# A change to a kernel

A Trainium2 kernel in raw Bass. Each change is traced through the code before it is run; then its result is given, and at the end why.

## The inputs

From the reference program:

~~~python
D_MODEL = 1024
BATCH = 1
SEQ = 256
DEPTH = 2
MLA_HEADS = 4
QK_NOPE_DIM = 128
QK_ROPE_DIM = 64
QK_HEAD_DIM = QK_NOPE_DIM + QK_ROPE_DIM
V_HEAD_DIM = 128
Q_LORA_RANK = 256
KV_LORA_RANK = 128
ROPE_THETA = 10000.0
SB_HEADS = 4
SB_HEAD_DIM = 128
D_FF = 2816
CONV_WIDTH = 3
BLOCK_Q = 128
SUB = 16
N_SUB = BLOCK_Q // SUB
EPS = 1e-6
N_MOD = 6
MLA_WIDTH = MLA_HEADS * V_HEAD_DIM
SB_WIDTH = SB_HEADS * SB_HEAD_DIM
IN_SPLITS = (Q_LORA_RANK, KV_LORA_RANK, QK_ROPE_DIM, SB_WIDTH, SB_WIDTH, SB_WIDTH, D_MODEL, D_MODEL)
D_IN = sum(IN_SPLITS)
IN_SPLIT_POINTS = [sum(IN_SPLITS[:i + 1]) for i in range(len(IN_SPLITS) - 1)]
GRID_W = 64
CTX_LEN = 256
HEAD_DIM = 64
N_HEADS_A = 8
N_KV_A = 2
N_HEADS_B = 8
N_KV_B = 2
BRANCH_WIDTH = 512
CONV_K = 3
WINDOW = 128
Q_BLOCK = 128
N_BRANCH = 3
N_EXPERTS = 16
EXPERT_HIDDEN = 1024
CAPACITY_FACTOR = 2
ROPE_BASE = 10000.0
NEG_INF = -1e30
KV_A = N_KV_A * HEAD_DIM
KV_B = N_KV_B * HEAD_DIM
KV_END = 2 * KV_A + 2 * KV_B
def setup_inputs(seed=0):
    out = dict(first_inputs(seed))
    for name, value in second_inputs(seed + 1).items():
        if name != "x":
            out[name + "_2"] = value
    return out
def setup_inputs(seed=0):
    import zlib
    import numpy as np
    out = dict(_drawn_inputs(seed))
    spreads = {}
    factors = {'g_norm1': 7.918,
     'b_in': 6.365,
     'g_q_lat': 8.0,
     'g_kv_lat': 8.0,
     'g_q_head': 8.0,
     'g_k_head': 8.0,
     'g_norm2': 5.15,
     'b_conv': 5.183,
     'ctx_2': 2.939,
     'g_mix_2': 5.053,
     'g_ffn_2': 17.013,
     'qg_a_2': 38.721,
     'kg_a_2': 37.868,
     'qg_b_2': 50.464,
     'kg_b_2': 58.255,
     'sink_b_2': 8.0}
    for name, (base, spread) in spreads.items():
        noise = np.random.default_rng([zlib.crc32(name.encode()), seed]).standard_normal(out[name].shape)
        drawn = base * np.exp(spread * noise) if base else spread * noise
        out[name] = __import__('jax').numpy.asarray(drawn.astype(out[name].dtype))
    for name, factor in factors.items():
        out[name] = (out[name] * factor).astype(out[name].dtype)
    return out
~~~

## The kernel

This version passes the check below. Parts that the changes do not touch are left out, as marked.

~~~python
from contextlib import ExitStack
import numpy as np
import concourse.bass as bass
from concourse import mybir
F32 = mybir.dt.float32
I32 = mybir.dt.int32
U32 = mybir.dt.uint32
ALU = mybir.AluOpType
ACT = mybir.ActivationFunctionType
AX = mybir.AxisListType.X
P = 128
T = 256
D = 1024
KT = D // P
SLOTS = 6
CH = 4096
EPS = 1e-6
FF = 2816
FT = FF // P
# ... lines 20 to 31 left out
def each(name, n):
    return [(name, i) for i in range(n)]
def shares(phase, site, t=0):
    def part(name, i, js, streams):
        return [(name, 4 * i + j, s) for j in js for s in streams]
    def run(name, tiles, streams):
# ... lines 38 to 44 stand in the diff
        if site == "second":
            return part("own", 7, range(4), (0,))
        if site == "heads":
            return part("own", 8 + t, range(4), (0,))
        c = t // 2
        if site == "up" and c < 2:
            return part("own", 10 + c, half, (0,))
        if site == "up" and c < 10:
            return part("next", c // 2 - 1, (2 * (c % 2) + t % 2,), (0,) if phase == "b0" else (0, 1))
        return []
    both = (0, 1) if phase == "d0" else (0,)
    if site == "a":
        return run("own", (16 + t,), both)
    if phase == "d0":
        if site == "b":
            return run("own", (24 + t,), both)
        if site == "c":
            return run("own", (36 + t,), both)
        return (run("own", range(33, 36), both) if t == 0 else []) + run("next", range(4 * t, 4 * t + 4), both)
    if site == "b":
        return run("own", range(24 + 2 * t, 26 + 2 * t) if t < 6 else (), both)
    if site == "c":
        return run("own", range(36 + 2 * t, 38 + 2 * t) if t < 6 else (), both)
    return []
# ... lines 69 to 123 left out
    return [("htok", 2 * tok) for tok in range(2 if layer else 4)]
def last_turns(layer):
    return [("htok", 2 * tok + 1) for tok in range(2 if layer else 4)]
def plan(phase):
# ... lines 128 to 134 stand in the diff
        out += each("br", 4) + [x for t in range(4, KT) for x in (("gates", t), ("br", t))]
        out += each("out", KT) + [("ss2", 0), ("up", 0), ("upv", 0)] + each("up", FT)[1:]
        out += [("ssx", 0)] * (phase == "b1") + each("down", KT)
    elif phase in ("d0", "d1"):
        layer = int(phase[1])
        out = [("ss1", 0)] + [("ssx", 0)] * layer + dense_jobs(layer) + branch_jobs("b", phase)
# ... lines 141 to 144 left out
    else:
# ... lines 146 to 149 left out
        for e in range(1, GROUP):
            out += [("eg", e), ("eu", e)]
            out += [("cols", 0)] + each("bc", 1 if phase[1] == "1" else 2) if g == 0 and e == 1 else []
            out += [("eh", e - 1), ("ey", e - 1)]
        out += [("eh", GROUP - 1), ("ey", GROUP - 1)] + (each("xs", KT) if g < GROUPS - 1 else [])
        out += each("scat", 2 * KT if phase == "e03" else KT)
        return each("pad", -len(out) % 8) + out
# ... lines 157 to 169 stand in the diff
    if phase[0] == "d":
        nexts = each("next", 4) if phase == "d0" else []
        return [("kv", 0), ("qa", 0), ("qb", 0), ("gatea", 0), ("own", 4), ("wa", 0), ("own", 5), ("gatea", 1), ("gateb", 0),
                ("own", 6), ("wb", 0), ("own", 7), ("gateb", 1), ("own", 8), ("conv", 0), ("conv", 1)] + nexts[:1] + \
            [("conv", 2)] + nexts[1:] + [("gatec", 0), ("wc", 0), ("own", 9), ("own", 10), ("gatec", 1), ("own", 11),
# ... lines 175 to 183 left out
NUMBER = {ph: {x: j for j, x in enumerate(PLANS[ph])} for ph in PHASES}
CONST = {}
ROUND = 12582912.0
TWO_PI = (6.28125, 0.0019350051879882812, 3.019916e-07)
PER = {
# ... lines 189 to 195 stand in the diff
    "b1": {
        "raw_ready": 8, "sq_ready": 18, "norm_log": 3, "root_ready": 6, "h_ready": 24, "act_step": 11,
        "log_ready": 1, "sb_ready": 4, "probs_ready": 8, "conv_ready": 22, "gate_ready": 22, "first_gate": 1,
        "gain_ready": 1, "up_ready": 1, "sum_ready": 2, "h_scaled": 24, "dve_step": 93, "softplus_ready": 1,
# ... lines 200 to 236 left out
NC_FIRST = CONST["window"][0]
NC_BOTH = CONST["rowhalf"][0]
NC_SECOND = NC_BOTH + NC_COLS - NC_FIRST
NC_ROOM = NC_FIRST + 1536
# ... lines 241 to 251 left out
class Book:
    def __init__(self, nc, ctx, per):
        self.nc, self.ctx, self.per = nc, ctx, per
        self.signals, self.engine, self.loop, self.seen, self.totals = [], None, None, {}, {}
    def semaphore(self, name):
        s = Signal(self, name)
        self.signals.append(s)
        return s
# ... lines 260 to 277 left out
class Signal:
    def __init__(self, book, name):
        self.book, self.name = book, name
        self.sem = book.ctx.enter_context(book.nc.semaphore(name))
        self.base = self.taken = self.made = self.all = 0
    def inc(self):
        self.made += 1
        self.all += 1
        return self.sem, 1
    def take(self, n=1):
        self.taken += n
        return self.sem, self.base + self.taken
    def skip(self, n=1):
        self.taken += n
class Rings:
    def __init__(self, nc, ctx):
        self.banks = [ctx.enter_context(nc.psum_tensor(f"bank{b}", [P, 512], F32)) for b in range(8)]
        self.full_sem = [ctx.enter_context(nc.semaphore(f"bank{b}_full")) for b in range(8)]
        self.free_sem = [ctx.enter_context(nc.semaphore(f"bank{b}_free")) for b in range(8)]
        self.slot_full = [ctx.enter_context(nc.semaphore(f"slot{s}_full")) for s in range(SLOTS)]
        self.slot_used = [ctx.enter_context(nc.semaphore(f"slot{s}_used")) for s in range(SLOTS)]
    def phase(self, name):
        self.name = name
        self.job0 = self.chunk0 = 0
        for ph in PHASES[:PHASES.index(name)]:
            self.job0 += len(PLANS[ph]) // 8
            self.chunk0 += CHUNKS[ph]
# ... lines 305 to 307 left out
    def bank(self, job, i=0):
        return self.banks[NUMBER[self.name][job, i] % 8]
    def full(self, job, i=0):
        b, n = self.use(job, i)
        return self.full_sem[b], n
    def free(self, job, i=0):
        b, n = self.use(job, i)
        return self.free_sem[b], n
    def filled(self, job, i=0):
        return self.full_sem[NUMBER[self.name][job, i] % 8], 1
# ... lines 318 to 323 stand in the diff
    def evac(self, job, i=0):
        b, n = self.use(job, i)
        return self.free_sem[b], n + 1
def two_stacks(nc, weights, held, const, par1, par2, c_rows, x_cols, positions, out, per):
    ctx = ExitStack()
    with ctx:
        def sb(name, shape, dt=F32):
            return ctx.enter_context(nc.sbuf_tensor(name, shape, dt))
        book = Book(nc, ctx, per)
        R = Rings(nc, ctx)
        ring = sb("ring", [P, SLOTS, CH])
        cst = sb("cst", [P, NC_ROOM])
# ... lines 336 to 338 left out
        mod_next = sb("mod_next", [P, 48, 2])
        mod = sb("mod", [P, 48, 2])
        gains = sb("gains", [P, KT, 2])
        small = sb("small", [P, 48])
        one1 = sb("one1", [1, P])
        X = sb("X", [P, KT, 2 * T])
# ... lines 345 to 353 left out
        ident, ones, block64 = const_of("ident"), const_of("ones"), const_of("block64")
# ... lines 355 to 367 left out
        def q1(L, name, j=0, w=1):
            at, _ = PAR1[name]
            return pars1[:, L, at + j:at + j + w]
# ... lines 371 to 373 left out
        def area(at, *shape):
            n = int(np.prod(shape))
            assert at + n <= WORK, (at, shape)
            a = work[:, at:at + n]
            if len(shape) == 2:
                a = a.rearrange("p (a b) -> p a b", a=shape[0])
            if len(shape) == 3:
                a = a.rearrange("p (a b c) -> p a b c", a=shape[0], b=shape[1])
            return a
        qf, kf = area(0, 6, T), area(1536, 6, T)
        sq = area(3072, 11, T)
        ms, rs = area(5888, 6, T), area(7424, 6, T)
        sp = area(8960, H1, 384)
        zm = area(10496, H1, 384)
        qsb, ksb = area(12032, H1, T), area(13056, H1, T)
        vmla = area(14080, 2, 512)
        krw, lat = h[:, 0, T:2 * T], h[:, 1:4, T:2 * T]
        latsq = h[:, 4:7, T:2 * T]
        vsb = X[:, 0:4, T:2 * T]
# ... lines 393 to 395 left out
        merged1 = area(8960, KT, T)
        sig1, tmp1 = area(11008, 2, 512), area(12032, 2, 512)
        hid = area(0, FT, T)
        conv1, sg1 = area(5632, 3, 512), area(7168, 2, T)
# ... lines 400 to 406 stand in the diff
        vt2 = area(2048, 4, 256)
        qf2, qb2 = area(3072, 4, 512), area(5120, 4, 512)
        y2 = {"a": qf2, "b": qb2, "c": area(0, 4, 512)}
        y2_first = {**y2, "c": area(3072, 4, 512)}
# ... lines 411 to 465 left out
        def blocks_of(places):
# ... lines 467 to 472 left out
            assert len(out) == CH // 512
            return out
        def weight_mix(n):
            at = (11264, 12800, 11264, 5120, 11264, 5120, 11264)[n]
# ... lines 477 to 494 stand in the diff
        held_in = [ctx.enter_context(nc.semaphore(f"held{n}_in")) for n in range(len(HELD_ALL))]
        vrow = room[:, 512:1536].rearrange("p (a b) -> p a b", a=2)
        posi = area(1280, T).bitcast(I32)
        csig = area(12032, 6, 512)
        craw = area(8960, 3 * D)[0:1]
        ang = area(0, 5, T)
        block = ctx.enter_context(nc.Block())
        @block.sync
# ... lines 503 to 519 stand in the diff
                        sp_.wait_ge(R.slot_used[s], i)
                        sp_.dma_start(ring[:, s, :], weights[bass.ds(i * SLOTS + s, 1)].rearrange("a p c -> (a p) c"))\
                           .then_inc(R.slot_full[s], 16)
            def single(c, arrived):
                s = c % SLOTS
                sp_.wait_ge(R.slot_used[s], c // SLOTS)
                if arrived is None:
                    sp_.dma_start(ring[:, s, :], weights[c]).then_inc(R.slot_full[s], 16)
                    return
                for j in range(4):
                    cols = slice(j * D, (j + 1) * D)
                    sp_.dma_start(ring[:, s, cols], weights[c, :, cols]).then_inc(arrived[j] if j < 3 else R.slot_full[s], 16)
# ... lines 532 to 541 left out
            for a, b in ((0, 4), (4, 7), (7, 8)):
                sp_.wait_ge(*R.evac("scat", b - 1))
                sp_.dma_start(out[:, a:b], X[:, a:b, 0:T]).then_inc(out_done, 16)
            sp_.wait_ge(out_done, 48)
        @block.gpsimd
        def _(pool):
# ... lines 548 to 551 left out
            pool.wait_ge(*R.evac("lat", 3))
# ... lines 553 to 556 left out
            pool.dma_start(X[:, :, T:2 * T], x_cols[:, 1]).then_inc(second_in, 16)
            pool.dma_start(cst[:, NC_BOTH:NC_SECOND], const[:, NC_FIRST:NC_COLS]).then_inc(second_in, 16)
# ... lines 559 to 598 left out
        def _(pe):
            book.start("PE")
            used = []
            def mm(o, l, r, start, stop, signal=None, turn=False):
                ins = nc.tensor.matmul(o, l, r, start=start, stop=stop, is_transpose=True) if turn else \
                    nc.tensor.matmul(o, l, r, start=start, stop=stop)
                if signal is not None:
                    ins.then_inc(*signal)
                elif used:
                    ins.then_inc(R.slot_used[used.pop(0) % SLOTS], 1)
            def product(job, i, groups):
                pe.wait_ge(*R.free(job, i))
                last = len(groups) - 1
                for g, (cols, terms) in enumerate(groups):
                    for n, (l, r) in enumerate(terms):
                        end = n == len(terms) - 1
                        mm(cols, l, r, n == 0, end, R.filled(job, i) if end and g == last else None)
            def turned(job, i, pieces):
                pe.wait_ge(*R.free(job, i))
# ... lines 618 to 621 left out
            def tile_of(c, k, j, w=512):
                return ring[:, c % SLOTS, k * w + j * P:k * w + (j + 1) * P]
            def sumsq(job, nt, each=1):
                pe.wait_ge(*R.free(job))
                bank = R.bank(job)
                for k in range(KT):
                    if k % each == 0:
                        pe.wait_ge(*tile_squared.take())
# ... lines 630 to 633 left out
            def from_h(job, i, c, j, nt, streams=0):
                pe.wait_ge(*R.free(job, i))
                bank = R.bank(job, i)
                for k in range(KT):
                    if streams:
                        pe.wait_ge(*h_ready.take(streams))
                    mm(bank[:, 0:nt], tile_of(c, k, j), h[:, k, 0:nt], k == 0, k == KT - 1,
                       R.filled(job, i) if k == KT - 1 else None)
            def from_raw(job, i, c, j, ready=None):
                pe.wait_ge(*R.free(job, i))
                for k in range(KT):
                    if ready:
# ... lines 646 to 673 stand in the diff
                    if i == 0:
                        pe.wait_ge(*R.evac("ksb", 3))
                    product("z", i, [(R.bank("z", i)[:, 0:T], [(ksb[:, i, 0:P], qsb[:, i, :])]),
                                     (R.bank("z", i)[:, T:384], [(ksb[:, i, P:T], qsb[:, i, P:T])])])
                pe.wait_ge(*R.loaded(low))
# ... lines 679 to 689 left out
                def head_squares(job, s0, rope):
                    for m in range(2):
                        pe.wait_ge(*R.free(job, m))
# ... lines 693 to 703 left out
                pe.wait_ge(*R.loaded(vs))
# ... lines 705 to 708 left out
                pe.wait_ge(*softplus_ready.take())
                for i in range(H1):
                    bank = R.bank("cum", i)
                    pe.wait_ge(*R.free("cum", i))
# ... lines 713 to 718 left out
                def both_gates(t):
                    cm, cs = R.chunk("gm", t // 4), R.chunk("gs", t // 4)
                    if t % 4 == 0:
                        pe.wait_ge(*R.loaded(cm))
                        pe.wait_ge(*R.loaded(cs))
# ... lines 724 to 729 left out
                for i in range(H1):
                    pe.wait_ge(*sb_ready.take())
                    bank = R.bank("sb_v", i)
                    if i == 0:
                        pe.wait_ge(*R.evac("vsb", 1))
                    pe.wait_ge(*R.free("sb_v", i))
# ... lines 736 to 738 left out
                def two_scores(i0):
                    for i in range(i0, i0 + 4):
                        hd, qt = divmod(i, 2)
                        n = (qt + 1) * P
                        pe.wait_ge(*R.free("s", i))
# ... lines 744 to 771 left out
                wm, ws = R.chunk("wm"), R.chunk("ws")
# ... lines 773 to 849 left out
            def dense(layer):
# ... lines 851 to 974 left out
                for s in range(nt // T):
                    rows = slice(32 * s, 32 * s + 16)
# ... lines 977 to 1010 left out
            def gate_pair(b, t):
# ... lines 1012 to 1019 left out
                first = n == 0
# ... lines 1021 to 1058 left out
            def experts(layer, g):
# ... lines 1060 to 1150 left out
                if last and layer == 0:
# ... lines 1152 to 1154 left out
                    def squares_of(s, tiles):
                        R.phase("d1")
                        job = ("ss1", "ssx")[s]
                        for t in tiles:
                            if t == 0:
                                pe.wait_ge(*R.free(job))
                            pe.wait_ge(*tile_squared.take())
# ... lines 1162 to 1182 left out
            pe.wait_ge(*one_ready.take())
# ... lines 1184 to 1200 left out
        def _(act):
# ... lines 1202 to 1209 left out
            def settle(ins):
                ins.then_inc(*act_step.inc())
                act.wait_ge(*act_step.take())
            def squares(job, nt, signal, tiles=range(KT)):
                for t in tiles:
                    act.wait_ge(*R.evac(job, t))
                    A(h[:, t, 0:nt], X[:, t, 0:nt], ACT.Square).then_inc(*signal.inc())
            def squares_few(layer, nt, tiles):
                room = few[layer].shape[1]
                for t in tiles:
                    act.wait_ge(*R.evac("out", t))
                    if t == room or t > room + 1:
                        act.wait_ge(*square_added.take())
                    A(few[layer][:, t % room, 0:nt], X[:, t, 0:nt], ACT.Square).then_inc(*sq_ready.inc())
            def squares_raw(job, tile0, signal, ready):
                for t in range(KT):
                    act.wait_ge(*R.evac(job, t))
                    A(h[:, t, 0:T], X[:, t, 0:T], ACT.Square).then_inc(*signal.inc())
                    if t == 0:
                        act.wait_ge(*gain_ready.take())
                        A(raw[:, :, T:T + 1], mod[:, tile0:tile0 + KT, 0:1], ACT.Copy)
                    A(raw[:, t, 0:T], X[:, t, 0:T], ACT.Identity, scale=gains[:, t, 0:1]).then_inc(*ready.inc())
            def norm_root(job, r, t):
                act.wait_ge(*R.full(job))
                A(r, R.bank(job)[:, 0:r.shape[1]], ACT.Ln, bias=const_of("eps"), scale=1.0 / D).then_inc(*norm_log.inc())
                act.wait_ge(*norm_log.take())
                settle(A(r, r, ACT.Exp, scale=-0.5))
                A(t, r, ACT.Square).then_inc(*root_ready.inc())
            def root(m, r, t):
                settle(A(r, m, ACT.Ln))
                settle(A(r, r, ACT.Exp, scale=-0.5))
                A(t, r, ACT.Square).then_inc(*root_ready.inc())
            def shifts(tile0, streams):
                for k in range(KT):
                    for s in streams:
                        act.wait_ge(*h_scaled.take())
# ... lines 1246 to 1259 stand in the diff
                    A(latsq[:, j] if j < 3 else sq[:, 10], bank, ACT.Square, bias=q1(L, "b_lat", j)).then_inc(*R.freed("lat", j))
                for job, to in (("qsb", qsb), ("ksb", ksb)):
                    for j in range(4):
                        act.wait_ge(*R.full(job, j))
                        A(to[:, j], R.bank(job, j)[:, 0:T], ACT.Identity, bias=q1(L, "b_" + job, j)).then_inc(*R.freed(job, j))
                    if job == "qsb":
                        act.wait_ge(*R.evac("sslat"))
                        root(ms[:, 0:2], rs[:, 0:2], sq[:, 0:2])
                if L == 0:
                    for n in range(2):
                        act.wait_ge(*angle_ready.take())
                        A(trig[:, n], ang[:, 1 + n], ACT.Sin).then_inc(*angles_done.inc())
# ... lines 1272 to 1275 left out
                A(sp[:, :, :], sp[:, :, :], ACT.Ln, bias=1.0).then_inc(*log_ready.inc())
                for j in range(10):
# ... lines 1278 to 1281 left out
                    A(sq[:, s], bank, ACT.Square).then_inc(*R.freed(job, i))
# ... lines 1283 to 1288 left out
                def both_gates(t):
# ... lines 1290 to 1294 left out
                    A(sig1[:, t % 2, T:512], bank[:, T:512], func, bias=q1(L, "b_gs", t)).then_inc(*R.freed("gates", t))
                act.wait_ge(*sb_ready.take(H1))
                both_gates(0)
                for i in range(H1):
                    act.wait_ge(*R.full("sb_v", i))
                    A(ysb[:, i], R.bank("sb_v", i)[:, 0:T], ACT.Copy).then_inc(*R.freed("sb_v", i))
                for job, i in mla_heads():
                    if job == "gates":
                        if i == 1:
                            both_gates(i)
                        elif i == 2:
# ... lines 1306 to 1308 left out
                            A(sig1[:, :, :], sig1[:, :, :], ACT.Sigmoid).then_inc(*first_gate.inc())
                    elif job == "s":
                        n, u = (i % 2 + 1) * P, i % 4
                        act.wait_ge(*top_ready.take())
                        A(sc1[:, u, 0:n], sc1[:, u, 0:n], ACT.Exp, bias=small[:, 4 + u:5 + u],
                          accum_out=small[:, 8 + u:9 + u]).then_inc(*probs_ready.inc())
                    elif job == "turn":
                        act.wait_ge(*R.full("turn", i))
                        A(pt1[:, i % 2], R.bank("turn", i)[:, 0:384], ACT.Copy).then_inc(*R.freed("turn", i))
                    else:
                        act.wait_ge(*R.full("mla_v", i))
                        A(ymla[:, i], R.bank("mla_v", i)[:, 0:T], ACT.Copy).then_inc(*R.freed("mla_v", i))
# ... lines 1321 to 1327 left out
                for p in range(FT + 1):
                    if p < FT:
                        act.wait_ge(*(R.full("up", p) if p else up_ready.take()))
# ... lines 1331 to 1333 left out
                        for half in range(2):
                            i = half * FT + p
                            ins = A(cv[:, half * T:(half + 1) * T], up_of(p, half), ACT.Identity,
                                    scale=q1(L, "cw", 2 * 2 * FT + i), bias=q1(L, "cb", i))
# ... lines 1338 to 1527 left out
        def _(dve):
            book.start("DVE")
            TS, TT, STT = nc.vector.tensor_scalar, nc.vector.tensor_tensor, nc.vector.scalar_tensor_tensor
            def settle(ins):
                ins.then_inc(*dve_step.inc())
                dve.wait_ge(*dve_step.take())
            def wide(a, n=2):
                return a.unsqueeze(1).to_broadcast([P, n, a.shape[1]])
            def modulate(jobs, junk, front=None):
                for n, (name, t, s) in enumerate(jobs):
                    c = R.chunk(name, t // 4)
                    if n == 0 and front is not None:
                        dve.wait_ge(front, 16)
                    elif n == 0 or jobs[n - 1][1] // 4 != t // 4:
                        dve.wait_ge(*R.loaded(c))
                    row = crow[:, 0] if R.name in ("a0", "b0") or R.name == "b1" and name == "own" else crow[:, 1 + s]
                    to = mod_next if name == "next" else mod
                    tile = ring[:, c % SLOTS, (t % 4) * D:(t % 4 + 1) * D]
                    first = n + 1 < len(jobs) and jobs[n + 1][1] == t
                    ins = STT(junk[:, :] if first else tile, tile, 1.0, row, ALU.mult, ALU.mult, accum_out=to[:, t, s:s + 1])
                    if first:
                        ins.then_inc(*product_done.inc())
                    elif n and jobs[n - 1][1] == t:
                        dve.wait_ge(*product_done.take())
                    if (n == len(jobs) - 1 or jobs[n + 1][1] // 4 != t // 4) and t % 4 == 3:
                        ins.then_inc(R.slot_used[c % SLOTS], 1)
            def biased(b_ada, t0, n):
                settle(TT(mod[:, t0:t0 + n], mod[:, t0:t0 + n], b_ada[:, t0:t0 + n].unsqueeze(2).to_broadcast([P, n, 2]), ALU.add))
            def modulation(b_ada, g, signal=dve_step):
                settle(TT(mod[:, 0:16], mod_next[:, 0:16], b_ada[:, 0:16].unsqueeze(2).to_broadcast([P, 16, 2]), ALU.add))
                gain(g, 8, signal)
            def gain(g, tile0, signal=dve_step):
                settle_to(STT(gains[:, :, :], mod[:, tile0:tile0 + 8], 1.0, g.unsqueeze(2).to_broadcast([P, KT, 2]), ALU.add, ALU.mult), signal)
# ... lines 1561 to 1592 left out
            def add_square(k, nt, ready):
                if k >= 0:
                    dve.wait_ge(*sq_ready.take())
                if k >= 1:
                    dense = R.name[0] == "d"
                    own = few[int(R.name[1])] if dense else h
# ... lines 1599 to 1615 left out
            def first_stack(L):
                if L:
                    norm("ss1", ms[:, 0], rs[:, 0], sq[:, 0], (0,))
                    for j in range(2):
                        dve.wait_ge(*R.full("lat", j))
                        TT(shifted[:, j:j + 1], R.bank("lat", j)[:, T:T + 1], q1(L, "b_lat", j), ALU.add)
                        TT(lat[:, j], R.bank("lat", j)[:, 0:T], rs[:, 0], ALU.mult).then_inc(*R.freed("lat", j))
# ... lines 1623 to 1625 left out
                dve.wait_ge(*R.full("sslat"))
                mean(ms[:, 0], R.bank("sslat")[:, 0:T], 256, "sslat")
                mean(ms[:, 1], R.bank("sslat")[:, T:512], 128, "sslat").then_inc(*R.freed("sslat"))
                dve.wait_ge(*R.evac("sslat"))
# ... lines 1630 to 1633 left out
                for i in range(H1):
                    dve.wait_ge(*R.full("z", i))
                    STT(zm[:, i], R.bank("z", i)[:, 0:384], SC_SB, const_of("past"), ALU.mult, ALU.add).then_inc(*R.freed("z", i))
                dve.wait_ge(*R.evac("z", H1 - 1))
                if L == 0:
                    dve.wait_ge(*angles_done.take(2))
                    settle(TS(trig[:, 1], trig[:, 1], const_of("sign"), None, ALU.mult))
                modulate(shares(R.name, "second"), spent)
                dve.wait_ge(*log_ready.take())
                STT(sp[:, :, :], zm[:, :, :], 0.0, sp[:, :, :], ALU.max, ALU.add).then_inc(*softplus_ready.inc())
# ... lines 1644 to 1661 left out
                for i in range(2):
                    dve.wait_ge(*R.full("vsb", i))
                    TT(X[:, 2 * i:2 * i + 2, T:2 * T], R.bank("vsb", i)[:, :].rearrange("p (a b) -> p a b", a=2),
                       vrow[:, L].rearrange("p (a b) -> p a b", a=2), ALU.add).then_inc(*R.freed("vsb", i))
# ... lines 1666 to 1678 left out
                def scores(i):
# ... lines 1680 to 1682 left out
                    STT(sc1[:, u, 0:n], R.bank("s", i)[:, 0:n], SC_MLA, mask, ALU.mult, ALU.add).then_inc(*R.freed("s", i))
                    dve.wait_ge(*R.evac("s", i))
                    settle(nc.vector.tensor_reduce(small[:, u:u + 1], sc1[:, u, 0:n], AX, ALU.max))
                    TS(small[:, 4 + u:5 + u], small[:, u:u + 1], -1.0, None, ALU.mult).then_inc(*top_ready.inc())
                def normed(i):
# ... lines 1688 to 1690 left out
                    TS(sc1[:, u, 0:n], sc1[:, u, 0:n], small[:, 12 + u:13 + u], None, ALU.mult).then_inc(*probs_normed.inc())
# ... lines 1692 to 1698 left out
                for t in range(KT):
                    dve.wait_ge(*R.full("br", t))
                    if t == 0:
                        dve.wait_ge(*first_gate.take())
                    elif t >= 2:
                        dve.wait_ge(*R.evac("gates", t))
# ... lines 1705 to 1710 stand in the diff
                norm("ss2", ms[:, 0], rs[:, 0], ms[:, 2], (0,))
                firsts = [R.bank(job) for job in ("up", "upv")]
                for n, job in enumerate(("up", "upv")):
                    dve.wait_ge(*R.full(job))
                    nc.vector.tensor_copy(shifted[:, n:n + 1], firsts[n][:, T:T + 1])
# ... lines 1716 to 1748 left out
                if L:
                    dve.wait_ge(second_in, 48)
                    modulation(q2(0, "b_ada", 0, 48), q2(0, "g1", 0, 8))
                    dve.wait_ge(*sq_ready.take(2))
# ... lines 1753 to 1765 left out
            def dense(layer):
# ... lines 1767 to 1883 left out
                rows = 32 * (nt // T) - 16
# ... lines 1885 to 1949 left out
            def settle_to(ins, signal):
                ins.then_inc(*signal.inc())
                dve.wait_ge(*signal.take())
# ... lines 1953 to 1972 left out
            def mix_weights(n):
# ... lines 1974 to 1981 left out
                TT(s4, a12, s2, ALU.subtract).then_inc(*weights_mixed.inc())
            def gate_pair(n, share, nt):
# ... lines 1984 to 1986 left out
                dve.wait_ge(*base_kept.take())
# ... lines 1988 to 1999 left out
                dve.wait_ge(*gates_open.take())
# ... lines 2001 to 2057 left out
            nc.vector.memset(one1[:, :], 1.0).then_inc(*one_ready.inc())
            nc.vector.memset(mod_next[:, :, :], 0.0)
            settle(nc.vector.memset(mod[:, :, :], 0.0))
            R.phase("a0")
            def rows(js):
                for j in js:
                    dve.wait_ge(*c_ready.take())
# ... lines 2065 to 2070 stand in the diff
                modulate(jobs[2:], spent)
            rows((0, 1))
# ... lines 2073 to 2079 stand in the diff
            for L in range(2):
# ... lines 2081 to 2097 stand in the diff
                R.phase(f"d{layer}")
                dense(layer)
                for g in range(GROUPS):
                    R.phase(PASSES[layer][g])
                    experts(layer, g)
# ... lines 2103 to 2114 left out
def chunks_of(i, stack, l):
    out = {}
    def put(name, a):
        out.update({(name, n): c for n, c in enumerate(a)})
    if stack == 1:
        w = i["w_in"][l]
        put("lat", chunked(np.concatenate([w[:, 0:448], w[:, 384:448]], 1), 512))
        for name, a in (("qsb", 448), ("ksb", 960), ("vsb", 1472)):
            put(name, chunked(w[:, a:a + 512], 512))
        uq = i["w_uq"][l].reshape(256, 4, 192)
        uq = np.concatenate([uq[:, :, :128].reshape(256, 512), uq[:, :, 128:].reshape(256, 256)], 1)
        ukv = i["w_ukv"][l].reshape(128, 4, 2, 128).transpose(0, 2, 1, 3).reshape(128, 1024)
        put("low", padded(np.concatenate([chunked(uq, 768), chunked(ukv, 1024)], 2)))
        put("gm", chunked(w[:, 1984:3008], 512))
        put("gs", chunked(w[:, 3008:4032], 512))
        put("wm", chunked(i["w_branch_mla"][l], 1024))
        put("ws", chunked(i["w_branch_sb"][l], 1024))
        put("out", chunked(i["w_out"][l], 512))
        put("up", chunked(i["w_up"][l].reshape(D, 2, 11, 256).transpose(0, 2, 1, 3).reshape(D, 2 * FF), 512))
        put("down", np.concatenate([padded(chunked(i["w_down"][l][a:a + 1024, half:half + 512], 512))
                                    for half in (0, 512) for a in range(0, FF, 1024)]))
        return out
    w, wb = i["w_in_2"][l], i["w_branch_2"][l]
    put("kv", chunked(w[:, 0:512], 512))
    put("qa", chunked(w[:, 512:1024], 512))
    put("qb", chunked(w[:, 1024:1536], 512))
    put("conv", chunked(w[:, 1536:3072].reshape(D, 3, 4, 128)[:, [1, 2, 0]].transpose(0, 2, 1, 3).reshape(D, 1536), 512))
    for n, b in enumerate("abc"):
        put("gate" + b, chunked(w[:, 3072 + n * 1024:3072 + (n + 1) * 1024], 512))
        put("w" + b, chunked(wb[n], 1024))
    put("out", chunked(i["w_out_2"][l], 512))
# ... lines 2146 to 2152 stand in the diff
            here = 2 * (stack - 1) + l
            named.update({("own", n): c for n, c in enumerate(ada[here])})
            named.update({("next", n): c for n, c in enumerate(ada[here + 1])} if here < 3 else {})
            out.append(np.stack([named[x] for x in CHUNK_PLANS[phase]]))
# ... lines 2157 to 2165 left out
def params(i):
    f = feature_cols
    b = i["b_in"]
    lat = np.concatenate([b[:, 0:448], b[:, 384:448]], 1)
    heads = lambda g: np.concatenate([f(g[:, :128]), f(np.concatenate([g[:, 128:], g[:, 128:]], 1))], -1)
# ... lines 2171 to 2180 left out
def kernel(**inputs):
# ... lines 2182 to 2185 left out
    streamed, kept = stream(i)
# ... lines 2187 to 2200 left out
~~~

## The check

Each version is built for the chip and then run in the instruction-level simulator with its race detector on. The run must end, and the outputs must be finite and agree with the reference within bounds. A version can fail by a data race, a semaphore race, a deadlock, NaN or inf, wrong values, a read of memory that it has not written, or a refusal by the build. The simulator fills memory that was never written with NaN and refuses most reads of bytes that still belong to an earlier tile. The race detector takes semaphore waits and drains, with what follows from them, as order. Queue order serves between TensorE's matmuls and transposes, except in the row-tile case below; on another engine it does not order a compute instruction's write after an earlier compute instruction's read, whatever the distance. It also counts as data races, when nothing orders them, two engines on one PSUM bank and 32-partition quadrant, reads included; two matmuls from different row tiles of one tiling mode into one bank and quadrant; and two Pool instructions in which different Q7 cores both read or both write the same 16 partitions, the cores being counted from each operand's start partition. A wait on an engine's compute instruction covers its earlier compute instructions. Most reads of SBUF or PSUM bytes last written under another tensor's name are refused, padding included.

## Change 1, to the kernel above

~~~diff
--- before.py
+++ after.py
@@ -38,7 +38,10 @@
         return [(name, j, s) for j in tiles for s in streams]
     half = (0, 1) if t % 2 == 0 else (2, 3)
     if phase == "a0":
-        return [x for i in range(4) for x in part("next", i, range(4), (0,))]
+        return [x for i in (2, 3, 0, 1) for x in part("next", i, range(4), (0,))]
+    if phase == "b0" and site in ("first", "second", "heads", "branches"):
+        chunks = {"first": (4, 5), "second": (6,), "heads": (7 + t,), "branches": (9,) if t == 3 else ()}[site]
+        return [x for i in chunks for x in part("own", i, range(4), (0,))]
     if phase[0] == "b":
         if site == "first":
             return [x for i in range(4, 7) for x in part("own", i, range(4), (0,))]
@@ -128,7 +131,9 @@
     if phase == "a0":
         return each("row", 6) + each("pad", 2)
     if phase[0] == "b":
-        out = [("ss1", 0)] + each("lat", 4) + each("qsb", 4) + [("sslat", 0)] + each("ksb", 4) + each("z", 4)
+        out = [("ss1", 0)] + each("lat", 4)
+        out += [("shrow", 0), ("qsb", 0), ("shcol", 0)] + each("qsb", 4)[1:] if phase == "b0" else each("qsb", 4)
+        out += [("sslat", 0)] + each("ksb", 4) + each("z", 4)
         out += each("q", 6) + each("k", 4) + each("vmla", 2) + each("ssq", 2) + each("ssk", 2) + each("vsb", 2)
         out += each("cum", 4) + [("swap", 0), ("swap", 1), ("gates", 0)] + each("sb_v", 4)
         out += mla_heads()
@@ -157,13 +162,18 @@
     return out + each("pad", -len(out) % 8)
 HELD = {"e00": [("gu", 3), ("gu", 6), ("gu", 7)], "e10": [("gu", 3), ("gu", 6), ("gu", 7), ("dn", 0), ("dn", 1)]}
 HELD_ALL = [(phase, x) for phase in ("e00", "e10") for x in HELD[phase]]
+AHEAD = [("next", 2), ("next", 3), ("lat", 0), ("next", 0), ("next", 1), ("qsb", 0)]
 def plan_chunks(phase):
     if phase == "a0":
-        return each("next", 4)
-    if phase[0] == "b":
+        return AHEAD
+    if phase == "b0":
+        out = [("own", 4), ("ksb", 0), ("own", 5), ("low", 0), ("own", 6), ("vsb", 0), ("own", 7), ("own", 8),
+               ("gm", 0), ("gs", 0), ("wm", 0), ("ws", 0), ("own", 9), ("gm", 1), ("gs", 1), ("out", 0), ("out", 1)]
+    elif phase == "b1":
         out = [("lat", 0), ("own", 4), ("qsb", 0), ("own", 5), ("ksb", 0), ("own", 6), ("low", 0), ("own", 7),
                ("vsb", 0), ("own", 8), ("own", 9), ("gm", 0), ("gs", 0), ("wm", 0), ("ws", 0),
                ("gm", 1), ("gs", 1), ("out", 0), ("out", 1)]
+    if phase[0] == "b":
         for c in range(11):
             out += [("up", c)] + ([("own", 10 + c)] if c < 2 else [("next", c // 2 - 1)] if c in (2, 4, 6, 8) else [])
         return out + each("down", 6)
@@ -189,7 +199,7 @@
     "b0": {
         "raw_ready": 8, "angles_done": 2, "sq_ready": 16, "norm_log": 2, "root_ready": 5, "h_ready": 16,
         "act_step": 10, "log_ready": 1, "sb_ready": 4, "probs_ready": 8, "conv_ready": 22, "gate_ready": 22,
-        "first_gate": 1, "gain_ready": 2, "up_ready": 1, "sum_ready": 1, "h_scaled": 16, "dve_step": 108,
+        "first_gate": 1, "gain_ready": 3, "shift_known": 1, "up_ready": 1, "sum_ready": 1, "h_scaled": 16, "dve_step": 108,
         "softplus_ready": 1, "lat_ready": 1, "q_scaled": 1, "k_scaled": 1, "q_ready": 1, "k_ready": 1,
         "top_ready": 8, "probs_normed": 8, "merged_ready": 8, "hid_ready": 22, "angle_ready": 2,
     },
@@ -318,6 +328,8 @@
     def freed(self, job, i=0):
         return self.free_sem[NUMBER[self.name][job, i] % 8], 1
     def chunk(self, name, i=0):
+        if self.name == "b0" and name in ("lat", "qsb"):
+            return AHEAD.index((name, i))
         return self.chunk0 + CHUNK_PLANS[self.name].index((name, i))
     def loaded(self, c):
         return self.slot_full[c % SLOTS], 16 * (c // SLOTS + 1)
@@ -400,7 +412,8 @@
         spent = area(14080, D)
         qsum = area(13568, 512)
         raw = area(11008, KT, T + 1)
-        shifted = small[:, 40:42]
+        shifted = small[:, 40:44]
+        front_raw, shift_row = X[:, :, T:2 * T], area(13568, 512)
         room = cst[:, NC_FIRST:NC_FIRST + 1536]
         trig = room[:, 0:512].rearrange("p (a b) -> p a b", a=2)
         kf2, kg2 = area(0, 2, 512), area(1024, 2, 512)
@@ -477,18 +490,19 @@
             return [area(at + 512 * i, 4, P) for i in range(3)]
         def weight_part(c, j, m, k):
             return ring[:, c % SLOTS, :].rearrange("p (k f) -> p k f", k=8)[:, 4 * k:4 * k + 4, (j + m) * P:(j + m + 1) * P]
-        names = ("weights_mixed", "tokens_mixed", "gates_open", "base_kept", "head_squared", "square_added", "raw_ready", "next_raw", "gain_ready", "up_ready", "matrix_ready", "shift_ready", "picks_ready", "one_ready", "angles_done", "logits_copied", "sq_ready", "tile_squared", "sum_ready", "next_sum", "norm_log", "root_ready", "h_scaled", "h_ready", "act_step", "dve_step", "log_ready", "k_moved",
+        names = ("weights_mixed", "tokens_mixed", "gates_open", "base_kept", "head_squared", "square_added", "raw_ready", "next_raw", "shift_known", "gain_ready", "up_ready", "matrix_ready", "shift_ready", "picks_ready", "one_ready", "angles_done", "logits_copied", "sq_ready", "tile_squared", "sum_ready", "next_sum", "norm_log", "root_ready", "h_scaled", "h_ready", "act_step", "dve_step", "log_ready", "k_moved",
                  "softplus_ready", "lat_ready", "q_scaled", "k_scaled", "sb_ready", "q_ready", "k_ready", "top_ready",
                  "probs_ready", "probs_normed", "merged_ready", "conv_ready", "gate_ready", "hid_ready", "c_ready", "product_done",
                  "angle_ready", "rows_ready", "picked_ready", "egate_ready", "logits_ready", "affinities_ready",
                  "parts_ready", "values_ready", "first_gate", "moved_by_act", "moved_by_dve")
-        (weights_mixed, tokens_mixed, gates_open, base_kept, head_squared, square_added, raw_ready, next_raw, gain_ready, up_ready, matrix_ready, shift_ready, picks_ready, one_ready, angles_done, logits_copied, sq_ready, tile_squared, sum_ready, next_sum, norm_log, root_ready, h_scaled, h_ready, act_step, dve_step, log_ready, k_moved, softplus_ready,
+        (weights_mixed, tokens_mixed, gates_open, base_kept, head_squared, square_added, raw_ready, next_raw, shift_known, gain_ready, up_ready, matrix_ready, shift_ready, picks_ready, one_ready, angles_done, logits_copied, sq_ready, tile_squared, sum_ready, next_sum, norm_log, root_ready, h_scaled, h_ready, act_step, dve_step, log_ready, k_moved, softplus_ready,
          lat_ready, q_scaled, k_scaled, sb_ready, q_ready, k_ready, top_ready, probs_ready, probs_normed,
          merged_ready, conv_ready, gate_ready, hid_ready, c_ready, product_done, angle_ready, rows_ready, picked_ready,
          egate_ready, logits_ready, affinities_ready, parts_ready, values_ready, first_gate, moved_by_act, moved_by_dve) = [book.semaphore(n) for n in names]
         c_in, const_in, par_in, x_in, second_in, pos_in, out_done = [ctx.enter_context(nc.semaphore(n)) for n in (
             "c_in", "const_in", "par_in", "x_in", "second_in", "pos_in", "out_done")]
         front_in = [ctx.enter_context(nc.semaphore(f"front{n}_in")) for n in range(4)]
+        lat_in = ctx.enter_context(nc.semaphore("lat_in"))
         bias_in = ctx.enter_context(nc.semaphore("bias_in"))
         tables_in = ctx.enter_context(nc.semaphore("tables_in"))
         quarter_in = [[ctx.enter_context(nc.semaphore(f"quarter{layer}{n}_in")) for n in range(3)] for layer in range(2)]
@@ -503,17 +517,16 @@
         def _(sp_):
             book.start("SP")
             sp_.dma_start(craw, c_rows).then_inc(c_in, 16)
-            for s in range(SLOTS):
-                if s < 4:
-                    sp_.dma_start(ring[:, s, 0:CH // 2], weights[s, :, 0:CH // 2]).then_inc(front_in[s], 16)
+            for s, half_in in enumerate((front_in[0], front_in[1], lat_in, front_in[2], front_in[3], None)):
+                if half_in is not None:
+                    sp_.dma_start(ring[:, s, 0:CH // 2], weights[s, :, 0:CH // 2]).then_inc(half_in, 16)
                     sp_.dma_start(ring[:, s, CH // 2:CH], weights[s, :, CH // 2:CH]).then_inc(R.slot_full[s], 16)
                 else:
                     sp_.dma_start(ring[:, s, :], weights[s]).then_inc(R.slot_full[s], 16)
-                if s == 1:
+                if s == 0:
                     sp_.dma_start(cst[:, 0:NC_BOTH], const[:, 0:NC_BOTH]).then_inc(const_in, 16)
                     sp_.dma_start(X[:, :, 0:T], x_cols[:, 0]).then_inc(x_in, 16)
-                if s == 4:
-                    sp_.dma_start(cst[:, NC_BOTH:NC_FIRST], const[:, NC_BOTH:NC_FIRST]).then_inc(tables_in, 16)
+            sp_.dma_start(cst[:, NC_BOTH:NC_FIRST], const[:, NC_BOTH:NC_FIRST]).then_inc(tables_in, 16)
             def repeated(first, end):
                 with sp_.Fori(first, end) as i:
                     for s in range(SLOTS):
@@ -646,28 +659,52 @@
                         pe.wait_ge(*ready.take())
                     mm(R.bank(job, i)[:, 0:T + 1], tile_of(c, k, j), raw[:, k], k == 0, k == KT - 1,
                        R.filled(job, i) if k == KT - 1 else None)
+            def unshifted():
+                c = R.chunk("lat")
+                for j in range(4):
+                    pe.wait_ge(*R.free("lat", j))
+                    for k in range(KT):
+                        if j == 0:
+                            if k == 0:
+                                pe.wait_ge(lat_in, 16)
+                            if k == 4:
+                                pe.wait_ge(*R.loaded(c))
+                            pe.wait_ge(*next_raw.take())
+                        mm(R.bank("lat", j)[:, 0:T], tile_of(c, k, j), front_raw[:, k], k == 0, k == KT - 1,
+                           R.filled("lat", j) if k == KT - 1 else None)
+                pe.wait_ge(*shift_known.take())
+                pe.wait_ge(*R.free("shrow"))
+                for k in range(KT):
+                    g = k % 4
+                    mm(R.bank("shrow")[32 * g:32 * g + 32, :], mod[:, k, 0:1].to_broadcast([P, 32]),
+                       ring[:, c % SLOTS, k * 512:(k + 1) * 512], k < 4, k >= 4, R.filled("shrow") if k == KT - 1 else None)
+                used.append(c)
             def first_stack(L):
                 if L == 0:
                     sumsq("ss1", T, 4)
-                pe.wait_ge(*R.loaded(R.chunk("lat")))
-                if L:
+                    unshifted()
+                else:
+                    pe.wait_ge(*R.loaded(R.chunk("lat")))
                     from_raw("lat", 0, R.chunk("lat"), 0, next_raw)
                     sumsum("ss1", qsum[:, 0:T], next_sum)
                     from_raw("lat", 1, R.chunk("lat"), 1)
-                first = 2 if L else 0
-                for j in range(first, 4):
-                    from_h("lat", j, R.chunk("lat"), j, T, 1 if j == first else 0)
-                used.append(R.chunk("lat"))
+                    for j in range(2, 4):
+                        from_h("lat", j, R.chunk("lat"), j, T, 1 if j == 2 else 0)
+                    used.append(R.chunk("lat"))
                 low, vs = R.chunk("low"), R.chunk("vsb")
                 for job in ("qsb", "ksb"):
                     c = R.chunk(job)
                     pe.wait_ge(*R.loaded(c))
                     for j in range(4):
-                        from_h(job, j, c, j, T)
+                        from_h(job, j, c, j, T, 1 if L == j == 0 and job == "qsb" else 0)
+                        if L == j == 0 and job == "qsb":
+                            pe.wait_ge(*R.evac("shrow"))
+                            product("shcol", 0, [(R.bank("shcol")[:, n:n + 1], [(shift_row[:, n * P:(n + 1) * P], ones[:, 0:1])])
+                                                 for n in range(4)])
                     used.append(c)
                     if job == "qsb":
                         bank = R.bank("sslat")
-                        pe.wait_ge(*R.evac("lat", 3))
+                        pe.wait_ge(*(R.evac("lat", 3) if L else R.evac("qsb", 0)))
                         product("sslat", 0, [(bank[:, 0:T], [(ones, latsq[:, 0]), (ones, latsq[:, 1])]),
                                              (bank[:, T:512], [(ones, latsq[:, 2])])])
                 for i in range(H1):
@@ -1246,14 +1283,24 @@
                         A(h[:, k, s * T:(s + 1) * T], h[:, k, s * T:(s + 1) * T], ACT.Identity,
                           bias=mod[:, tile0 + k, s:s + 1]).then_inc(*h_ready.inc())
             def first_stack(L):
+                if L == 0:
+                    act.wait_ge(*gain_ready.take())
+                    for t in range(KT):
+                        A(front_raw[:, t], X[:, t, 0:T], ACT.Identity, scale=gains[:, t, 0:1]).then_inc(*next_raw.inc())
                 norm_root("ss1", rs[:, 0], sq[:, 0])
+                if L == 0:
+                    act.wait_ge(*shift_known.take())
                 shifts(0, (0,))
-                if L:
-                    for j in range(2):
-                        act.wait_ge(*R.evac("lat", j))
-                        A(latsq[:, j], lat[:, j], ACT.Square, bias=shifted[:, j:j + 1])
-                        A(lat[:, j], lat[:, j], ACT.Identity, bias=shifted[:, j:j + 1])
-                for j in range(2 if L else 0, 4):
+                if L == 0:
+                    act.wait_ge(*R.full("shrow"))
+                    A(shift_row[:, :], R.bank("shrow")[:, :], ACT.Copy).then_inc(*R.freed("shrow"))
+                    act.wait_ge(*R.evac("shcol"))
+                for j in range(2 if L else 4):
+                    act.wait_ge(*R.evac("lat", j))
+                    own = lat[:, j] if j < 3 else krw
+                    A(latsq[:, j] if j < 3 else sq[:, 10], own, ACT.Square, bias=shifted[:, j:j + 1])
+                    A(own, own, ACT.Identity, bias=shifted[:, j:j + 1])
+                for j in range(2 if L else 4, 4):
                     act.wait_ge(*R.full("lat", j))
                     bank = R.bank("lat", j)[:, 0:T]
                     A(lat[:, j] if j < 3 else krw, bank, ACT.Identity, bias=q1(L, "b_lat", j))
@@ -1705,6 +1752,7 @@
                     TT(tmp1[:, t % 2], R.bank("br", t)[:, :], sig1[:, t % 2], ALU.mult).then_inc(*R.freed("br", t))
                     dve.wait_ge(*R.evac("br", t))
                     TT(merged1[:, t], tmp1[:, t % 2, 0:T], tmp1[:, t % 2, T:512], ALU.add).then_inc(*merged_ready.inc())
+                    modulate(shares(R.name, "branches", t), spent)
                 biased(q1(L, "b_ada", 0, 48), 16, 24)
                 gain(q1(L, "g2", 0, 8), 32, gain_ready)
                 residual("out", 16, 1, sum_ready)
@@ -2065,6 +2113,8 @@
                     TT(crow[:, j // 2, 512 * (j % 2):512 * (j % 2) + 512], R.bank("row", j)[:, :], csig[:, j], ALU.mult)\
                         .then_inc(*R.freed("row", j))
                 dve.wait_ge(*R.evac("row", js[-1]))
+            def wide_bias(t0, n):
+                return q1(0, "b_ada", t0, n).unsqueeze(2).to_broadcast([P, n, 2])
             def chunk_sums(i):
                 jobs = shares("a0", "")[4 * i:4 * i + 4]
                 modulate(jobs[:2], spent, front_in[i])
@@ -2073,7 +2123,6 @@
             chunk_sums(0)
             rows((2, 3))
             chunk_sums(1)
-            chunk_sums(2)
             dve.wait_ge(par_in, 16)
             dve.wait_ge(x_in, 16)
             dve.wait_ge(const_in, 16)
@@ -2081,17 +2130,26 @@
                 book.enter(f"b{L}")
                 R.phase(f"b{L}")
                 if L == 0:
+                    settle(nc.vector.memset(small[:, 0:1], 0.0))
+                    settle(TT(mod[:, 8:16], mod_next[:, 8:16], wide_bias(8, 8), ALU.add))
+                    gain(q1(0, "g1", 0, 8), 8, gain_ready)
+                    R.phase("a0")
+                    rows((4, 5))
+                    R.phase("b0")
                     rooted("ss1", ms[:, 0], rs[:, 0], sq[:, 0])
-                    R.phase("a0")
-                    chunk_sums(3)
-                    settle(nc.vector.memset(small[:, 0:1], 0.0))
-                    modulation(q1(0, "b_ada", 0, 48), q1(0, "g1", 0, 8))
-                    R.phase("b0")
                     apply_root(rs[:, 0], (0,))
                     R.phase("a0")
-                    rows((4, 5))
+                    chunk_sums(2)
+                    chunk_sums(3)
+                    R.phase("b0")
+                    settle(nc.vector.memset(small[:, 0:1], 0.0))
+                    settle_to(TT(mod[:, 0:8], mod_next[:, 0:8], wide_bias(0, 8), ALU.add), shift_known)
+                    for j in range(4):
+                        dve.wait_ge(*R.full("lat", j))
+                        TT(lat[:, j] if j < 3 else krw, R.bank("lat", j)[:, 0:T], rs[:, 0], ALU.mult).then_inc(*R.freed("lat", j))
+                    dve.wait_ge(*R.full("shcol"))
+                    STT(shifted, R.bank("shcol")[:, 0:4], 1.0 / 32, q1(0, "b_lat", 0, 4), ALU.mult, ALU.add).then_inc(*R.freed("shcol"))
                     dve.wait_ge(tables_in, 16)
-                    R.phase("b0")
                 first_stack(L)
                 book.leave(f"b{L}")
             for layer in range(2):
@@ -2146,7 +2204,8 @@
     return out
 def stream(i):
     ada = [np.asarray(a).T.reshape(12, 4, P, D).transpose(0, 2, 1, 3).reshape(12, P, CH) for a in (*i["w_ada"], *i["w_ada_2"])]
-    out, kept = [ada[0][0:4]], []
+    first = {**chunks_of(i, 1, 0), **{("next", n): c for n, c in enumerate(ada[0])}}
+    out, kept = [np.stack([first[x] for x in AHEAD])], []
     for phase, l, stack in (("b0", 0, 1), ("b1", 1, 1), ("d0", 0, 2), ("e00", 0, 0), ("d1", 1, 2), ("e10", 1, 0)):
         if stack:
             named = chunks_of(i, stack, l)
~~~

### Trace

1. Hunks in order.
- `shares`: the a0 order becomes next 2, 3, 0, 1. b0 own chunks become 4, 5 / 6 / 7+t / 9 at `branches` t=3.
- `plan`: b0 gains jobs `shrow` and `shcol`.
- `AHEAD`, `plan_chunks`, `chunk` and `stream`: six chunks lead, and b0 drops lat and qsb.
- `PER`: gain_ready 3, shift_known 1.
- `shifted` takes 4 columns. `front_raw` is the second half of X. `shift_row` is work 13568..14080.
- SP: the front loads are reordered, with `lat_in` and a later `tables_in`.
- PE: `unshifted`, the shcol product, and the sslat wait.
- ACT: `front_raw`, the shrow copy, and biases by `shifted`.
- DVE: `branches` sums, and the prologue is reordered.

2. Ring and stream. Before, chunks were 4 + 19 up to `up`; now 6 + 17. The total stays 23, so `("up", 0)` stays chunk 23. `AHEAD` is next2→0, next3→1, lat→2, next0→3, next1→4, qsb→5. SP pairs slots 0, 1, 3, 4 with front_in[0..3] and slot 2 with `lat_in`. `chunk_sums(2)` takes jobs[8:12], which are next 0, so c=3 and front_in[2]. That matches slot 3. `chunk_sums(3)` matches slot 4. The first two tiles lie in the first half; the later pair waits on `R.loaded(c)`. `stream` stacks the same AHEAD names from `first`, with ada[0].

3. Can the ring block? Chunk 6 own4 reuses slot 0 (next2, summed first). 7 ksb takes slot 1. 8 own5 takes slot 2, which needs lat released: `used.append(c)` is popped at the first unsignalled matmul of qsb 0. 9 low takes slot 3 after `chunk_sums(2)`, 10 own6 slot 4, 11 vsb slot 5 after qsb. 12 own7 and 13 own8 reuse slots 0 and 1. 14 gm waits on own5, 15 gs on low, 16 wm on own6, 17 ws on vsb. 18 own9 waits on own7, released in the heads. At `branches` t=3, DVE needs only chunk 18, and 14 to 17 ask for nothing later than that. 19 waits on own8. 20 and 21 wait on gm0 and gs0, used by gates 0 to 3. No cycle in the printed order.

4. Banks of b0: ss1 0, lat 1-4, shrow 5, qsb0 6, shcol 7, qsb1-3 on 0, 1, 2, sslat 3, ksb 4-7. lat3 (bank 4) and shrow (bank 5) need rows 4 and 5 evacuated. `rows((4, 5))` now comes before `rooted`, so that is satisfied. qsb2 needs lat0 freed, and DVE frees it before waiting for shcol. Lines counting the jobs and pads are partly left out; `each("pad", -len(out) % 8)` rounds whatever length results. How pads are counted is unseen.

5. Circular wait among engines? DVE: gain_ready, rows 4/5, root, h_scaled, sums 0 and 1, shift_known, four lat evacuations, shcol. ACT: gain_ready, eight next_raw, ss1 root, shift_known, h_ready, shrow copy, shcol evacuation. PE: ss1, four lat on next_raw, shift_known, shrow, qsb0 on h_ready, then shcol on evac shrow. ACT waits for shcol only after copying shrow and giving h_ready, so PE gets through. ACT does not serve qsb0 before that, but shcol has its own bank. sslat waits for `R.evac("qsb", 0)`, which ACT gives after all latsq writes, so it covers them. The order closes.

6. Shift product arithmetic. For k=0..7, g=k%4, output partitions are 32g..32g+32 and start is true for k<4. Each quadrant is opened once and added to once; the Trainium skill's PSUM page puts the clear on bank × written quadrants, so four open groups are independent. Each uses all 128 rows and its own column tile, so no row tiles clash. Every row in quadrant g holds the sum for k=g and g+4. Summing 128 rows against ones gives 32 times the total, and `1.0 / 32` undoes it. The shcol product starts four one-matmul groups in columns 0..3; a later start clears bits, not data. Output is [128, 1], lhsT [128, 128], rhs [128, 1]: agreed. The moving 512 fp32 columns fill one bank. The stationary operand has step 0 over 32 columns, within its partition; no quoted rule bars it.

7. Lat value: (W·(x·gain))·rs + W·shift + b. `front_raw` is X·gains, DVE multiplies by `rs[:, 0]`, and `shifted` adds the rest. All four tiles get it, krw included through j=3. `STT(shifted, ...)` has [P, 4] on each operand and one PSUM input, legal on VectorE.

8. Who fills the newly read bytes? `mod_next` tiles 8..15 are summed, then `settle(memset small)` covers those accumulator writes before the TT. The same guard stands before tiles 0..7. `mod[:, 0:8]` reaches PE and ACT by shift_known. `gains` reaches ACT by gain_ready, which also follows DVE's x_in wait. X's second half is written by ACT before PE reads it, signalled per tile. DVE's vsb write there comes after full("vsb"), behind PE's reads. Pool's x_cols load into it must already clear b1's vsb use; its waits are left out.

9. `shift_row` overlaps csig[:, 3] and ksb heads 2-3. csig 3 was read by `rows((2, 3))`, before shift_known, which PE and thus ACT follow. ksb 2 is written after full("ksb", 2), behind PE's shcol reads. `spent` overlaps vmla, but with one stream `first` is false, so junk is never written.

10. Counts. gain_ready: front, g2, next layer = 3. dve_step: two memsets and one TT replace memset, TT, gain, so 3 against 3, and 108 stands. act_step is untouched. next_raw is absent from PER; now 8 more are made and 8 taken in b0, and b1 takes 9..16 if unlisted signals run on. The Book lines are left out, yet tile_squared is likewise unlisted in b0 and is taken in several phases. This remains the weak spot.

11. In-place pairs on ACT: `Square` reads `own`, then `Identity` writes it with no wait between. The check says queue order does not order a write after an earlier read on this engine. The form existed for j<2 of layer 1 and is extended here to four tiles, so it adds no new kind of access, but the rule leaves some doubt. `branches` t=3 writes mod tiles 36..39; `biased` reads them after DVE's own `R.evac("br", 4..7)` waits, which cover it.

12. Weighing. No certain fault was found. Doubt remains over the unseen Book base for next_raw, the ACT in-place pair, and the use of `small[:, 42:44]`. The riskiest new access is PE reading `mod[:, k, 0:1]` and the lat slot for shrow; `pe.wait_ge(*shift_known.take())` and `R.loaded(c)` close it. The forecast is a pass.

Verdict before the run: it passes the check (chance of passing: 77 in 100).

### Result

The version passed the check. It also gave the right result on a Trainium2 chip.

## Why change 1 passed

A near version failed with a data race:

~~~text
RaceCondition: Single-core race (core 0)
READ(mod_next) without proper synchronization with prior op WRITE(mod_next) which is DVE instruction #12, but this READ is only synchronized with DVE instructions through #11.
Prior Instruction I-11060 : DVE TensorScalarPtr wait:S[front1_in]>=16 out=[dt.float32@ring_set+4096:[[24576, 128], [1, 1024]], dt.float32@mod_next_set+24:[[96, 128], [1, 1]]] in=[dt.float32@ring_set+4096:[[24576, 128], [1, 1024]], 1, dt.float32@crow_set:[[3072, 128], [1, 1024]]] op0=AluOpType.mult reverse0=False op1=AluOpType.mult reverse1=False apply_transpose=False is_tensor_scalar_addr=False is_scalar_tensor_tensor=True is_tensor_tensor_scan=False negate_second_output=False 
[cut]
~~~

From that version to this one (the hunks that bear on the fault; 2 others are left out):

~~~diff
--- before.py
+++ after.py
@@ -200,5 +200,5 @@
         "raw_ready": 8, "angles_done": 2, "sq_ready": 16, "norm_log": 2, "root_ready": 5, "h_ready": 16,
         "act_step": 10, "log_ready": 1, "sb_ready": 4, "probs_ready": 8, "conv_ready": 22, "gate_ready": 22,
-        "first_gate": 1, "gain_ready": 3, "shift_known": 1, "up_ready": 1, "sum_ready": 1, "h_scaled": 16, "dve_step": 106,
+        "first_gate": 1, "gain_ready": 3, "shift_known": 1, "up_ready": 1, "sum_ready": 1, "h_scaled": 16, "dve_step": 108,
         "softplus_ready": 1, "lat_ready": 1, "q_scaled": 1, "k_scaled": 1, "q_ready": 1, "k_ready": 1,
         "top_ready": 8, "probs_normed": 8, "merged_ready": 8, "hid_ready": 22, "angle_ready": 2,
@@ -2131,6 +2131,10 @@
                 R.phase(f"b{L}")
                 if L == 0:
+                    settle(nc.vector.memset(small[:, 0:1], 0.0))
                     settle(TT(mod[:, 8:16], mod_next[:, 8:16], wide_bias(8, 8), ALU.add))
                     gain(q1(0, "g1", 0, 8), 8, gain_ready)
+                    R.phase("a0")
+                    rows((4, 5))
+                    R.phase("b0")
                     rooted("ss1", ms[:, 0], rs[:, 0], sq[:, 0])
                     apply_root(rs[:, 0], (0,))
@@ -2139,11 +2143,9 @@
                     chunk_sums(3)
                     R.phase("b0")
+                    settle(nc.vector.memset(small[:, 0:1], 0.0))
                     settle_to(TT(mod[:, 0:8], mod_next[:, 0:8], wide_bias(0, 8), ALU.add), shift_known)
                     for j in range(4):
                         dve.wait_ge(*R.full("lat", j))
                         TT(lat[:, j] if j < 3 else krw, R.bank("lat", j)[:, 0:T], rs[:, 0], ALU.mult).then_inc(*R.freed("lat", j))
-                    R.phase("a0")
-                    rows((4, 5))
-                    R.phase("b0")
                     dve.wait_ge(*R.full("shcol"))
                     STT(shifted, R.bank("shcol")[:, 0:4], 1.0 / 32, q1(0, "b_lat", 0, 4), ALU.mult, ALU.add).then_inc(*R.freed("shcol"))
~~~

The easiest place to break is the early read of `mod_next[:, 8:16]`. The last DVE instructions of `chunk_sums(1)` write its tiles 12 to 15 through `accum_out`. Inside the chunk their only increment is `slot_used`, on the final one, and DVE never waits on it. The preceding wait, `R.evac("row", 3)` in `rows((2, 3))`, covers only what came before the chunk.

The message says exactly this. The write is at `mod_next_set+24`, tile 12, stream 0, with `wait:S[front1_in]>=16`; it is DVE #12, and the read is covered only through #11. On the printed lines three memsets, two rows, four sums and two rows make 11. The message does not name the reader; it is likely `settle(TT(mod[:, 8:16], mod_next[:, 8:16], ...))`.

This version puts `settle(nc.vector.memset(small[:, 0:1], 0.0))` before that TT. The check's rule decides: a wait on an engine's compute instruction covers its earlier compute instructions. A second such memset guards tiles 0 to 7, and `dve_step` rises from 106 to 108 for the two. The kernel before the change had the same memset before `modulation(...)`.

The near version also waited for `full("lat", 3)` before `rows((4, 5))`, though lat 3 and row 4 share bank 4: likely a deadlock, but the message reports only the race. Here the rows come first. The Trainium skill's VectorE page says DRAIN does not make same-engine read-after-write safe.

The trace in hindsight. The forecast was right. Step 8 decided it: `settle(memset small)` covers the accumulator writes before each TT. Step 4 closed the bank 4 wait and step 10 the `dve_step` count. 

Steps 3, 4, 8 and 10 leaned on left-out lines: `mla_heads` order, pad handling, Pool's waits and the Book's handling of `next_raw`. Step 10's third `gain_ready` user is a guess. The pass settles, for the check, the `next_raw` base, the ACT `Square` and `Identity` pair, and `small[:, 42:44]`.

To carry over. When a reordering moves a read closer to same-engine accumulator writes, find the wait or explicit drain that covers the last of those writes; a wait taken before them, or an increment that engine never waits on, directly or through another engine, does not order the read.
